# A change to a kernel

A Trainium2 kernel in Tile. Each change is traced through the code before it is run; then its result is given, and at the end why.

## The inputs

From the reference program:

~~~python
D_MODEL = 1024
BATCH = 1
SEQ = 512
DEPTH = 2
GRID_W = 64
CTX_LEN = 256
N_MIXERS = 3
EPS = 1e-6
POOL_WINDOWS = (2, 4, 8, 16)
POOL_GROUPS = 4
POOL_GW = D_MODEL // POOL_GROUPS
HEAD_DIM = 128
N_HEADS = D_MODEL // HEAD_DIM
N_KV_HEADS = N_HEADS // 2
QKV_WIDTH = (N_HEADS + 2 * N_KV_HEADS) * HEAD_DIM
ROPE_BASE = 10000.0
Q_BLOCK = 128
CHUNK = 128
GMLP_HALF = 2 * D_MODEL
GMLP_GROUPS = 8
GMLP_GW = GMLP_HALF // GMLP_GROUPS
D_FF = 4 * D_MODEL
kernel_name = "hybrid_pool_gqa_gmlp_dit_block"
_drawn_inputs = setup_inputs
def setup_inputs(seed: int = 0) -> dict:
    key = jax.random.key(seed)
    ks = jax.random.split(key, 24)
    f32 = jnp.float32
    D = D_MODEL
    nP, nA, nG = n_layers_of(0), n_layers_of(1), n_layers_of(2)
    def nrm(k, shape, s):
        return jax.random.normal(k, shape, f32) * s
    return {
        "x": nrm(ks[0], (BATCH, SEQ, D), 1.0),
        "c": nrm(ks[1], (BATCH, D), 1.0),
        "ctx": nrm(ks[2], (BATCH, CTX_LEN, D), 1.0),
        "c_ctx": nrm(ks[3], (D,), 1.0),
        "ada_w": nrm(ks[4], (DEPTH, D, 6 * D), 0.5 * D ** -0.5),
        "ada_b": nrm(ks[5], (DEPTH, 6 * D), 0.02),
        "norm_g": 1.0 + nrm(ks[6], (DEPTH, 2, D), 0.02),
        "mlp_w1": nrm(ks[7], (DEPTH, D, D_FF), D ** -0.5),
        "mlp_w2": nrm(ks[8], (DEPTH, D_FF, D), D_FF ** -0.5),
        "pool_w": nrm(ks[9], (nP, POOL_GROUPS, POOL_GW, POOL_GW), POOL_GW ** -0.5),
        "pool_scale": 1.0 + nrm(ks[10], (nP, D), 0.02),
        "attn_w_qkv": nrm(ks[11], (nA, D, QKV_WIDTH), D ** -0.5),
        "attn_w_o": nrm(ks[12], (nA, N_HEADS * HEAD_DIM, D), (N_HEADS * HEAD_DIM) ** -0.5),
        "attn_q_g": 1.0 + nrm(ks[13], (nA, HEAD_DIM), 0.02),
        "attn_k_g": 1.0 + nrm(ks[14], (nA, HEAD_DIM), 0.02),
        "gm_w_in": nrm(ks[15], (nG, D, 2 * GMLP_HALF), D ** -0.5),
        "gm_ln_g": 1.0 + nrm(ks[16], (nG, GMLP_HALF), 0.02),
        "gm_ln_b": nrm(ks[17], (nG, GMLP_HALF), 0.02),
        "gm_ws": nrm(ks[18], (nG, GMLP_GROUPS, CHUNK, CHUNK), CHUNK ** -0.5),
        "gm_bs": nrm(ks[19], (nG, GMLP_GROUPS, CHUNK), 0.02),
        "gm_w_out": nrm(ks[20], (nG, GMLP_HALF, D), GMLP_HALF ** -0.5),
        "final_g": 1.0 + nrm(ks[21], (D,), 0.02),
    }
def setup_inputs(seed=0):
    import zlib
    import numpy as np
    out = dict(_drawn_inputs(seed))
    spreads = {}
    factors = {'ctx': 5.938,
     'norm_g': 4.136,
     'pool_scale': 8.0,
     'attn_q_g': 26.809,
     'attn_k_g': 28.134,
     'final_g': 7.471}
    for name, (base, spread) in spreads.items():
        noise = np.random.default_rng([zlib.crc32(name.encode()), seed]).standard_normal(out[name].shape)
        drawn = base * np.exp(spread * noise) if base else spread * noise
        out[name] = __import__('jax').numpy.asarray(drawn.astype(out[name].dtype))
    for name, factor in factors.items():
        out[name] = (out[name] * factor).astype(out[name].dtype)
    return out
~~~

## The kernel

This version passes the check below. Parts that the changes do not touch are left out, as marked.

~~~python
import math
from contextlib import ExitStack
import concourse.bass as bass
import concourse.tile as tile
from concourse import mybir
from concourse._compat import with_exitstack
F32 = mybir.dt.float32
F32R = mybir.dt.float32r
AF = mybir.ActivationFunctionType
ALU = mybir.AluOpType
AX = mybir.AxisListType
P = 128
D = 1024
KT = D // P
SEQ = 512
CTX = 256
T = SEQ + CTX
FF = 4096
CH = 256
NCH = FF // CH
HD = 128
NH = 8
NKV = 4
EPS = 1e-6
WINDOWS = (2, 4, 8, 16)
PAD = 8
PADW = PAD + SEQ + PAD + CTX + PAD
LAT0 = PAD
CTX0 = PAD + SEQ + PAD
GRID_W = 64
PASSES = ((0, 0), (0, 1), (1, 0))
CG = 4
ADA_1 = (0, 2, 4, 5, 6, 1, 7, 3, 8, 9, 10, 11)
STRASSEN_FROM = (5, 4)
BEHIND = 600
@with_exitstack
def dit_block_kernel(ctx: ExitStack, tc: tile.TileContext, xT, cols, adab, adaw, w1, w2, wqkv, wo,
                     poolw, gvec, rope, edge, eye, out):
    nc = tc.nc
    act, dve, pool, pe = nc.scalar, nc.vector, nc.gpsimd, nc.tensor
    def sb(stack, name, bufs):
        return stack.enter_context(tc.tile_pool(name=name, bufs=bufs))
# ... lines 43 to 51 left out
    mm, aux = (ctx.enter_context(tc.tile_pool(name=n, bufs=b, space=bass.MemoryType.PSUM))
# ... lines 53 to 58 left out
    def new(p, shape, dt, tag, bufs=None):
        uid[0] += 1
        kw = {"bufs": bufs} if bufs else {}
        return p.tile(shape, dt, tag=tag, name=f"{tag}{uid[0]}", **kw)
    def ps_mm():
        return new(mm, [P, 1024], F32, "mm")
    def ps_aux():
        return new(aux, [P, 512], F32, "aux")
    def hilo(hi, lo, src, lo_eng=dve):
        act.activation(hi, src, AF.Copy)
        lo_eng.tensor_tensor(lo, src, hi.bitcast(F32), op=ALU.subtract)
    ident = const.tile([P, P], F32, tag="ident", name="ident")
    nc.sync.dma_start(ident, eye)
    pcol = const.tile([P, 8, KT], F32, tag="pcol", name="pcol")
    nc.sync.dma_start(pcol, cols)
    h_lat = big.tile([P, KT, SEQ], F32, tag="h_lat", name="h_lat")
    h_ctx = big.tile([P, KT, CTX], F32, tag="h_ctx", name="h_ctx")
    praw = (praws, [P, 1024], F32, "praw")
    ada_acc = ada_r = None
    edges = pp.tile([P, 4, 2, PAD], F32, tag="edges", name="edges")
# ... lines 79 to 82 left out
    bcol = pp.tile([P, 2, 48], F32, tag="bcol", name="bcol")
# ... lines 84 to 88 left out
    pw = pp.tile([P, KT, 256], F32, tag="pw", name="pw")
# ... lines 90 to 95 left out
    ones_r = const.tile([P, P], F32R, tag="ones", name="ones")
# ... lines 97 to 100 left out
    neghalf = const.tile([P, 8], F32, tag="neghalf", name="neghalf")
    pool.memset(neghalf, -0.5)
    mod = [const.tile([P, 48, 2], F32, tag=f"mod{i}", name=f"mod{i}") for i in range(2)]
    dve.tensor_copy(mod[1], bcol[:, 1].unsqueeze(2).to_broadcast([P, 48, 2]))
    am = [[const.tile([P, KT, 2], F32, tag=f"am{i}{j}", name=f"am{i}{j}") for j in range(2)] for i in range(2)]
    gp = const.tile([P, KT, 2], F32, tag="gp", name="gp")
    s_f = const.tile([P, KT, 2], F32, tag="s_f", name="s_f")
# ... lines 108 to 115 left out
    dve.tensor_copy(s_w[:, :, :2], s_f)
    def load_w(src, lo_eng=dve, ring=None, raw=None):
        t = new(wp, [P, 2, 1024], F32R, "w")
        if raw is None:
            raw = new(*(ring or (raws, [P, 1024], F32, "raw")))
            nc.sync.dma_start(raw, src)
        hilo(t[:, 0], t[:, 1], raw, lo_eng)
        return t
    def a_scale(i, j, k0, k1):
        ns = 1 if i and j else 2
        g = pcol[:, 2 * i + j, k0:k1].unsqueeze(2).to_broadcast([P, k1 - k0, ns])
        s = (1 + 3 * j) * 8
        dve.scalar_tensor_tensor(am[i][j][:, k0:k1, :ns], mod[i][:, s + k0 : s + k1, :ns], 1.0, g, op0=ALU.add, op1=ALU.mult)
    def ada_done(i, b):
        k0 = 4 * (b % 2)
        if b // 2 in (1, 4):
            a_scale(i, b // 2 // 3, k0, k0 + 4)
        if i == 0 and b // 2 == 2:
            g = pcol[:, 4, k0 : k0 + 4].unsqueeze(2).to_broadcast([P, 4, 2])
            dve.tensor_tensor(gp[:, k0 : k0 + 4], mod[0][:, 16 + k0 : 20 + k0], g, op=ALU.mult)
    def ada0_block(b):
        ada0_done(b, ada0_products(b))
    def ada0_products(b):
        ps = ps_aux()
        for u in range(4):
            if (b, u) in ((5, 3), (9, 3)):
                t = new(mc, [P, 1024], F32, "mc")
                nc.sync.dma_start(t, adaw[0, b, u])
            elif b in landing:
                t = landing[b][:, u]
                nc.sync.dma_start(t, adaw[0, b, u])
            elif early:
                t = early.pop(0)
            else:
                t = new(*praw)
                nc.sync.dma_start(t, adaw[0, b, u])
            for kk in range(2):
                kt = 2 * u + kk
                o = kt % CG * (P // CG)
                pe.matmul(ps[o : o + P // CG, :512], s_w[:, kt], t[:, kk * 512 : kk * 512 + 512],
                          start=kt < CG, stop=kt >= KT - CG)
        row = new(sc, [P, 512], F32, "sc")
        act.activation(row, ps[:, :512], AF.Copy)
        return row
    def ada0_done(b, row):
        pt = ps_aux()
        for c in range(4):
            pe.transpose(pt[:, c * P : c * P + P], row[:, c * P : c * P + P], ident)
        tmp = new(sm, [P, 4, 2], F32, "sm8")
        sums = pt.rearrange("p (c j s) -> p c s j", c=4, j=CG)[:, :, :2]
        dve.tensor_reduce(tmp, sums, axis=AX.X, op=ALU.add)
        bias = bcol[:, 0, 4 * b : 4 * b + 4].unsqueeze(2).to_broadcast([P, 4, 2])
        dve.tensor_tensor(mod[0][:, 4 * b : 4 * b + 4], tmp, bias, op=ALU.add)
        ada_done(0, b)
    def ada1_block(b):
# ... lines 171 to 186 left out
        for s in streams:
            r = ada_r
            hilo(r[0], r[1], acc[:, s])
            ps = ps_aux()
            for x in range(2):
                pe.matmul(ps, ones_r, r[x], start=x == 0, stop=x == 1)
            row = new(sc, [1, 512], F32, "sc")
            act.activation(row, ps[:1], AF.Copy)
            rows.append(row)
        yield
        for s, row in zip(streams, rows):
            pt = ps_aux()
            for c in range(4):
                pe.transpose(pt[:, c : c + 1], row[:, c * P : c * P + P], ident[:1, :1])
            x = mod[1][:, 4 * b : 4 * b + 4, s]
            dve.tensor_tensor(x, pt[:, :4], x, op=ALU.add)
        ada_done(1, b)
    def hs(k0, k1, c0, n):
        if c0 < SEQ:
            return h_lat[:, k0:k1, c0 : c0 + n]
        return h_ctx[:, k0:k1, c0 - SEQ : c0 - SEQ + n]
    def new_m(name, ctx_too=True):
        parts = [[big.tile([P, KT, SEQ], F32R, tag=t, name=f"{name}_{t}") for t in ("m_hi", "m_lo")]]
        if ctx_too:
            parts.append([[mc.tile([P, 4, CTX], F32R, tag="mc", name=f"{name}_c{x}{i}") for i in range(2)] for x in range(2)])
        return parts
    def ms(m, x, k, c0, n):
        if c0 < SEQ:
            return m[0][x][:, k, c0 : c0 + n]
        k0, k = (k.start // 4, slice(k.start % 4, (k.stop - 1) % 4 + 1)) if isinstance(k, slice) else (k // 4, k % 4)
        return m[1][x][k0][:, k, c0 - SEQ : c0 - SEQ + n]
    def squares(acc, k, w, c0, n, place=None, eng=dve):
        if acc is None:
            acc = new(accp[0], [P, w, n], F32, accp[1]) if place is None else place
            act.activation(acc, hs(k, k + w, c0, n), AF.Square)
        else:
            sq = new(sc, [P, w, n], F32, "sc")
            act.activation(sq, hs(k, k + w, c0, n), AF.Square)
            eng.tensor_tensor(acc, acc, sq, op=ALU.add)
        return acc
    def all_squares(c0, n, place=None, k1=KT):
        acc, w = None, 512 // n if place is None else place.shape[1]
        for k in range(0, k1, w):
            acc = squares(acc, k, w, c0, n, place)
        return acc
    def rstd_cols(n, accs, ps):
        m = n // P
        sums = [acc[:, j] for acc in accs for j in range(acc.shape[1])]
        for i in range(m):
            for j, x in enumerate(sums):
                pe.matmul(ps[:, i : i + 1], x[:, i * P : i * P + P], ones[:, :1], start=j == 0, stop=j == len(sums) - 1)
        var = new(sm, [P, m], F32, "sm8")
        dve.tensor_scalar(var, ps[:, :m], 1.0 / D, EPS, op0=ALU.mult, op1=ALU.add)
        rr = new(sm, [P, m], F32, "sm8")
        pool.tensor_tensor(rr, var, neghalf[:, :m], op=ALU.pow)
        return rr
    def spread_rstd(n, accs, bank=None):
        ps, o = (ps_aux(), 256) if bank else (ps_mm(), 512)
        rr = rstd_cols(n, accs, ps)
        return spread(rr, n, ps[:, o : o + n])
    def spread(rr, n, ps):
        for i in range(n // P):
            pe.matmul(ps[:, i * P : i * P + P], rr[:, i : i + 1].to_broadcast([P, P]), ident, start=True, stop=True)
        return ps
    def rstd(c0, n, acc=None, place=None, bank=None):
        ps = spread_rstd(n, [all_squares(c0, n) if acc is None else acc], bank)
        rb = new(rbp[0], [P, n], F32, rbp[1]) if place is None else place
        act.activation(rb, ps, AF.Copy)
        return rb
    def modulated(i, j, ranges, m, both=True):
        for k in range(0, KT, 2):
            for c0, n, rb in ranges:
                s = 0 if c0 < SEQ else 1
                w = 512 // n
                for k0 in range(k, k + 2, w):
                    t = new(sc, [P, w, n], F32, "sc")
                    dve.tensor_tensor(t, hs(k0, k0 + w, c0, n), rb.unsqueeze(1).to_broadcast([P, w, n]), op=ALU.mult)
                    for x in range(w):
                        a, b = am[i][j][:, k0 + x, s : s + 1], mod[i][:, 24 * j + k0 + x, s : s + 1]
                        if not both or (k0 + x) % 2 == 0:
                            act.activation(t[:, x], t[:, x], AF.Identity, scale=a, bias=b)
                        else:
                            dve.tensor_scalar(t[:, x], t[:, x], a, b, op0=ALU.mult, op1=ALU.add)
                    hilo(ms(m, 0, slice(k0, k0 + w), c0, n), ms(m, 1, slice(k0, k0 + w), c0, n), t)
            yield
    def norm_steps(i, j, c0, n, m, acc=None, place=None, bank=None):
        rb = rstd(c0, n, acc, place, bank)
        yield
        yield from modulated(i, j, [(c0, n, rb)], m)
    def step(steps):
        while steps:
            try:
                next(steps[0])
                return
            except StopIteration:
                steps.pop(0)
    def run(*steps):
        steps = list(steps)
        while steps:
            step(steps)
    def add_gated(dt, ps, gate, c0, n):
        s = 0 if c0 < SEQ else 1
        h = hs(dt, dt + 1, c0, n)[:, 0]
        dve.scalar_tensor_tensor(h, ps, gate[:, dt, s : s + 1], h, op0=ALU.mult, op1=ALU.add)
    def blocks_of(ranges):
        for c0, n in ranges:
            while n > 0:
                k = min(n, 512 - c0 % 512)
                yield c0, k
                c0, n = c0 + k, n - k
    def m1_chunk(ws, outs, m, groups):
        n = max(c + n for rs in groups for c, n in rs)
        pss = []
        for _ in range(0, len(ws), 1024 // n):
            ps = ps_mm()
            pss.extend(ps[:, i * n : i * n + n] for i in range(1024 // n))
        for ranges in groups:
            for w, ps in zip(ws, pss):
                for k in range(KT):
                    for wx in range(2):
                        lhs = w[:, wx, k * P : k * P + P]
                        for ax in range(2 - wx):
                            for c0, cn in blocks_of(ranges):
                                pe.matmul(ps[:, c0 : c0 + cn], lhs, ms(m, ax, k, c0, cn),
                                          start=k + wx + ax == 0, stop=k == KT - 1 and wx == 1)
        m1_done(outs, pss)
    def m1_done(outs, pss):
        for a, ps in zip(outs, pss):
            n = ps.shape[1]
            r = new(rp, [P, T], F32, "r")[:, :n]
            act.activation(r, ps, AF.Relu)
            hi = a[:, 0, :n]
            act.activation(hi, r, AF.Square)
            act.activation(r, r, AF.Square)
            dve.tensor_tensor(a[:, 1, :n], r, hi.bitcast(F32), op=ALU.subtract)
    def strassen_inputs(m, xs, tmp, cuts):
        def quarter(i, j):
            return [m[0][x][:, 4 * i : 4 * i + 4, 256 * j : 256 * j + 256] for x in range(2)]
        def total(dst, a, b, op):
            s, e = (new(tmp[0], [P, 4, 256], F32, tmp[1]) for _ in range(2))
            with tc.high_priority(offset=-BEHIND):
                for o, x in ((s, 0), (e, 1)):
                    dve.tensor_tensor(o, a[x].bitcast(F32), b[x].bitcast(F32), op=op)
                dve.tensor_tensor(s, s, e, op=ALU.add)
                hilo(dst[0], dst[1], s)
        b11, b12, b21, b22 = (quarter(i, j) for i in range(2) for j in range(2))
        b7, b6, b1 = ([t[:, x] for x in range(2)] for t in xs)
        sums = ((b7, b21, b22, ALU.add), (b6, b11, b12, ALU.add), (b1, b11, b22, ALU.add),
                (b12, b12, b22, ALU.subtract), (b21, b21, b11, ALU.subtract))
        def steps(todo):
            for x in todo:
                total(*x)
                yield
        return (b22, b12, b21, b11, b7, b6, b1), [steps(sums[i:j]) for i, j in zip((0,) + cuts, cuts + (5,))]
    def m1_strassen(raw, inputs, a, op, m=None):
        op = op()
        a11, a12, a21, a22 = (raw[:, i, 512 * j : 512 * j + 512] for i in range(2) for j in range(2))
        ps, px, py = ps_mm(), ps_aux(), ps_aux()
        places = [ps[:, i * 256 : i * 256 + 256] for i in range(4)] + [px[:, :256], px[:, 256:], py[:, :256]]
        parts = [(a11, a12, ALU.add, -1), (a11, None, None, 1), (a22, None, None, 1), (a21, a22, ALU.add, -1),
                 (a12, a22, ALU.subtract, 1), (a21, a11, ALU.subtract, 1), (a11, a22, ALU.add, 1)]
        if m:
            parts += [(a12, None, None, 1), (a21, None, None, 1)]
        got = []
        for n, (x, y, how, sign) in enumerate(parts):
            w = op(n)
            got.append(w)
            if y is not None:
                t = new(sc, [P, 512], F32, "sc")
                pool.tensor_tensor(t, x, y, op=how)
                x = t
            if sign > 0:
                hilo(w[:, 0], w[:, 1], x, pool if n == 6 else dve)
            else:
                act.activation(w[:, 0], x, AF.Copy, scale=-1.0)
                dve.scalar_tensor_tensor(w[:, 1], x, -1.0, w[:, 0].bitcast(F32), op0=ALU.mult, op1=ALU.subtract)
            if n < 7:
                for k in range(4):
                    for wx in range(2):
                        for ax in range(2 - wx):
                            pe.matmul(places[n], w[:, wx, k * P : k * P + P], inputs[n][ax][:, k],
                                      start=k + wx + ax == 0, stop=k == 3 and wx == 1)
        q = ps.rearrange("p (q n) -> p q n", q=4)
        t = new(sc, [P, 2, 256], F32, "sc")
        act.activation(t, q[:, 0::3], AF.Copy)
        c, d = (new(rp, [P, T], F32, "r")[:, :512].rearrange("p (q n) -> p q n", q=2) for _ in range(2))
        dve.tensor_tensor(c, q[:, 1:3], t, op=ALU.subtract)
        for i in range(2):
            dve.tensor_tensor(d[:, i], q[:, 2 - i], t[:, i], op=ALU.add)
        dve.tensor_tensor(d, d, px.rearrange("p (q n) -> p q n", q=2), op=ALU.add)
        dve.tensor_tensor(d, d, py[:, :256].unsqueeze(1).to_broadcast([P, 2, 256]), op=ALU.add)
        blocks = a.rearrange("p t x (b n) -> p (t x b) n", n=256)
        todo = [(c, c, 1, 5), (d, d, 0, 7)]
        if m:
            pc = ps_aux()
            for t, ws in enumerate(((got[1], got[7]), (got[8], got[2]))):
                for k in range(KT):
                    for wx in range(2):
                        for ax in range(2 - wx):
                            pe.matmul(pc[:, t * 256 : t * 256 + 256], ws[k // 4][:, wx, k % 4 * P : k % 4 * P + P],
                                      ms(m, ax, k, SEQ, CTX), start=k + wx + ax == 0, stop=k == KT - 1 and wx == 1)
            todo.append((new(sc, [P, 2, 256], F32, "sc"), pc.rearrange("p (q n) -> p q n", q=2), 2, 6))
        for r, src, o, stride in todo:
            hi, lo = (blocks[:, o + x : o + x + stride + 1 : stride] for x in (0, 3))
            act.activation(r, src, AF.Relu)
            act.activation(hi, r, AF.Square)
            act.activation(r, r, AF.Square)
            dve.tensor_tensor(lo, r, hi.bitcast(F32), op=ALU.subtract)
    beside = []
    def m2_chunk(ws, a, gate, ranges, side=None, start=(), at=6, each=None):
        blocks = list(blocks_of(ranges))
        for dt in range(KT):
            if dt in (4, 7):
                step(beside)
            if side is not None:
                if dt == at:
                    side.extend(start)
                step(side)
            if dt % 4 < 2:
                ps = ps_mm()
                places = [ps[:, c0 % SEQ + i * SEQ : c0 % SEQ + i * SEQ + n] for i, (c0, n) in enumerate(blocks)]
            else:
                places = [ps_aux()[:, :n] for _, n in blocks]
            for t in range(2):
                for wx in range(2):
                    lhs = ws[t][:, wx, dt * P : dt * P + P]
                    for ax in range(2 - wx):
                        for ps, (c0, n) in zip(places, blocks):
                            pe.matmul(ps, lhs, a[:, t, ax, c0 : c0 + n], start=t + wx + ax == 0,
                                      stop=t == 1 and wx == 1)
            for ps, (c0, n) in zip(places, blocks):
                add_gated(dt, ps, gate, c0, n)
            if each:
                each(dt)
    def mlp(i, m, total, last, first=None, between=None, ahead=None, strassen=None, acts=(), ws=()):
        gate = mod[i][:, 40:48]
        prev, acts, sides = None, list(acts), []
        for c in range(NCH):
            w2s = ()
            if prev is not None and 5 <= c < NCH - 1:
                w2s = [load_w(w2[i, 2 * c - 2 + t]) for t in range(2)]
            if not acts:
                several = 2 if first and c == 0 else 1
                acts = [new(ap_, [P, 2, 2, T], F32R, "act") for _ in range(several)]
                if strassen and c > 1 and c >= strassen[0]:
                    raw = strassen[2]()
                    for t in range(2):
                        nc.sync.dma_start(raw[:, t], w1[i, 2 * c + t])
                    m1_strassen(raw, inputs, acts[0], strassen[3], m if total > SEQ else None)
                    ws = ()
                else:
                    ws = ws or [load_w(w1[i, 2 * c + t]) for t in range(2 * several)]
                outs = [a[:, t] for a in acts for t in range(2)]
                if not ws:
                    pass
                elif several > 1:
                    m1_chunk(ws, outs, m, first)
                else:
# ... lines 445 to 455 left out
            if prev is not None:
                side = [sides.pop(0)] if sides else []
                m2_chunk(w2s or [load_w(w2[i, 2 * c - 2 + t]) for t in range(2)], prev, gate, [(0, total)], side)
                run(*side)
            prev = a
        wa, wb = ([load_w(w2[i, 2 * c + t]) for t in range(2)] for c in (NCH - 2, NCH - 1))
        (rng, each, after), rest = last[0], last[1:]
        m2_chunk(wa, prev, gate, [rng])
# ... lines 464 to 468 left out
        after = ()
# ... lines 470 to 474 left out
    bands = pp.tile([P, 4, 3, P + 2 * PAD], F32, tag="bands", name="bands")
    steps = [pp.tile([P, P + 4 * PAD], F32, tag=f"step{i}", name=f"step{i}") for i in range(3)]
    for z in (0, P + 2 * PAD):
        pool.memset(steps[0][:, z : z + 2 * PAD], 0.0)
    dve.tensor_copy(steps[0][:, 2 * PAD : 2 * PAD + P], ident)
    cur, lo_, hi_ = steps[0], 0, P + 4 * PAD
# ... lines 481 to 494 left out
                dve.scalar_tensor_tensor(dst, src, 1.0 / win, steps[0][:, o : o + dst.shape[1]], op0=ALU.mult, op1=ALU.subtract)
    segs = ((0, 0, SEQ), (1, SEQ, CTX))
    by_hand = ExitStack()
    by_hand.enter_context(tc.manual_schedule(engines={mybir.EngineType.PE}))
    turned = [big.tile([P, 4, D], F32, tag=t, name=f"turned_{t}") for t in ("m_hi", "m_lo")]
    accs = [None, None]
    for k in range(0, KT, 2):
        for s, c0, n in segs:
            ps = ps_aux() if s else ps_mm()
            for i in range(n // P):
                for kk in range(2):
                    pe.transpose(ps[:, i * 256 + kk * P : i * 256 + kk * P + P], hs(k + kk, k + kk + 1, c0 + i * P, P)[:, 0], ident)
            dst, src = turned[s][:, : n // P, k * P : k * P + 256], ps.rearrange("p (i c) -> p i c", c=256)
            if s:
                dve.tensor_copy(dst, src)
                accs[s] = squares(accs[s], k, 2, c0, n)
            else:
                act.activation(dst, src, AF.Copy)
                for kk in range(2):
                    accs[s] = squares(accs[s], k + kk, 1, c0, n)
    for s, c0, n in segs:
        rr = rstd_cols(n, [accs[s]], ps_aux())
        for i in range(n // P):
            t = turned[s][:, i]
            if i % 2:
                act.activation(t, t, AF.Copy, scale=rr[:, i : i + 1])
            else:
                dve.tensor_scalar(t, t, rr[:, i : i + 1], None, op0=ALU.mult)
    pooled = {}
    def pool_tile(k):
        g = k // 2
        if k % 2:
            places = [ps_aux(), ps_aux()[:, :CTX]]
        else:
            ps = ps_mm()
            places = [ps[:, :SEQ], ps[:, SEQ:T]]
        w = WINDOWS[g] // 2
        for s, c0, n in segs:
            for i in range(n // P):
                e = 1 if i == 0 else 2 if i == n // P - 1 else 0
                a = PAD if e == 1 else PAD + 1 - w
                b = PAD + P if e == 2 else PAD + P + w
                o = i * P - PAD
                pe.matmul(places[s][:, o + a : o + b], turned[s][:, i, k * P : k * P + P], bands[:, g, e, a:b],
                          start=i == 0, stop=i == n // P - 1, skip_group_check=True)
        return k, places
    def scaled(k, places):
        if k % 2 == 0:
            pooled[k // 2] = new(ap_, [P, 2, 2, T], F32R, "act")
        for s, c0, n in segs:
            hi, lo = (pooled[k // 2][:, k % 2, x, c0 : c0 + n] for x in range(2))
            a = am[0][0][:, k, s : s + 1]
            act.activation(hi, places[s], AF.Copy, scale=a)
            dve.scalar_tensor_tensor(lo, places[s], a, hi.bitcast(F32), op0=ALU.mult, op1=ALU.subtract)
    aw = [new(wp, [P, KT, 256], F32R, "w") for _ in range(2)]
    for k in range(0, KT, 4):
        hilo(aw[0][:, k : k + 4], aw[1][:, k : k + 4], pw[:, k : k + 4])
    accs = [None, None]
    def mix(dt):
        ps = ps_mm()
        for n, (kc, (wx, ax)) in enumerate((kc, p) for kc in range(2) for p in PASSES):
            lhs = aw[wx][:, dt // 2 * 2 + kc, dt % 2 * P : dt % 2 * P + P]
            for s, c0, w in segs:
                pe.matmul(ps[:, c0 : c0 + w], lhs, pooled[dt // 2][:, kc, ax, c0 : c0 + w], start=n == 0, stop=n == 5)
        return ps
    tails = []
    def mixed(dt, ps):
        for s, c0, n in segs:
            add_gated(dt, ps[:, c0 : c0 + n], gp, c0, n)
            if dt < KT - 1:
                accs[s] = squares(accs[s], dt, 1, c0, n, eng=pool)
            else:
                tails.append(new(sc, [P, 1, n], F32, "sc"))
                act.activation(tails[s], hs(dt, dt + 1, c0, n), AF.Square)
    row = ada0_products(2)
    tile0 = pool_tile(0)
    ada0_done(2, row)
    scaled(*tile0)
    scaled(*pool_tile(1))
    row = ada0_products(4)
    scaled(*pool_tile(2))
    ada0_done(4, row)
    scaled(*pool_tile(3))
    for dt in range(8):
        ps = mix(dt)
        if dt == 0:
            row = ada0_products(3)
        elif dt == 3:
            row = ada0_products(5)
        mixed(dt, ps)
        if dt in (1, 2, 3, 4):
            tile = pool_tile(dt + 3)
            if dt == 1:
                ada0_done(3, row)
            elif dt == 3:
                ada0_done(5, row)
            scaled(*tile)
        if dt == 4:
            for b, tag in ((6, "m_hi"), (8, "m_lo")):
                landing[b] = big.tile([P, 4, D], F32, tag=tag, name=f"block{b}")
            ws = [load_w(w1[0, t]) for t in range(2)]
        if dt == 5:
            row = ada0_products(7)
        elif dt == 6:
            ada0_done(7, row)
    row = ada0_products(6)
    by_hand.enter_context(tc.manual_schedule(engines={mybir.EngineType.DVE, mybir.EngineType.Activation}))
    stats = ps_aux()
    rrs = [rstd_cols(n, [accs[s], tails[s]], stats[:, 4 * s : 4 * s + n // P]) for s, _, n in segs]
    ada0_done(6, row)
    row = ada0_products(8)
    rbs = [spread(rrs[s], n, ps_aux()[:, :n]) for s, _, n in segs]
    ada0_done(8, row)
    m = new_m("m")
    units = [u for k in range(0, KT, 2) for u in ((0, k, 1), (0, k + 1, 1), (1, k, 2))]
    act0 = new(ap_, [P, 2, 2, T], F32R, "act")
    pss = [ps_mm()[:, :T] for _ in range(2)]
    held = {}
    def normed(u):
        s, k, w = units[u]
        _, c0, n = segs[s]
        t = held[u] = new(sc, [P, w, n], F32, "sc")
        if s:
            dve.tensor_tensor(t, hs(k, k + w, c0, n), rbs[s].unsqueeze(1).to_broadcast([P, w, n]), op=ALU.mult)
        else:
            dve.scalar_tensor_tensor(t[:, 0], hs(k, k + 1, c0, n)[:, 0], am[0][1][:, k, :1], rbs[s], op0=ALU.mult, op1=ALU.mult)
    def moved(u):
        s, k, w = units[u]
        _, c0, n = segs[s]
        t, hi = held[u], ms(m, 0, slice(k, k + w), c0, n)
        if s:
            for x in range(w):
                act.activation(t[:, x], t[:, x], AF.Identity, scale=am[0][1][:, k + x, 1:2], bias=mod[0][:, 24 + k + x, 1:2])
            act.activation(hi, t, AF.Copy)
        else:
            act.activation(hi, t, AF.Identity, bias=mod[0][:, 24 + k, :1])
    def used(u):
        s, k0, w = units[u]
        _, c0, n = segs[s]
        k = slice(k0, k0 + w)
        t, hi, lo = held.pop(u), ms(m, 0, k, c0, n).bitcast(F32), ms(m, 1, k, c0, n)
        if s:
            dve.tensor_tensor(lo, t, hi, op=ALU.subtract)
        else:
            dve.scalar_tensor_tensor(lo, t, mod[0][:, 24 + k0, :1], hi, op0=ALU.add, op1=ALU.subtract)
        for k in range(k0, k0 + w):
            for wt, ps in zip(ws, pss):
                for wx in range(2):
                    for ax in range(2 - wx):
                        pe.matmul(ps[:, c0 : c0 + n], wt[:, wx, k * P : k * P + P], ms(m, ax, k, c0, n),
                                  start=k + wx + ax == 0, stop=k == KT - 1 and wx == 1)
    for u in range(len(units) + 2):
        if u < len(units):
            normed(u)
        if 0 < u <= len(units):
            moved(u - 1)
        if u > 1:
            used(u - 2)
        if u == 1:
            last = ada0_products(9)
        elif u == 3:
            ada0_done(9, last)
    ws = [load_w(w1[0, 2 + t]) for t in range(2)]
    by_hand.close()
    m1_done([act0[:, t] for t in range(2)], pss)
    def rest_of_shift():
        rest = s_w[:, :, :2]
        dve.tensor_tensor(rest, mod[0][:, :KT], mod[0][:, :KT], op=ALU.subtract)
        ps = ps_aux()
        for kc in range(2):
            for g in range(4):
                o = g * (P // CG)
                pe.matmul(ps[o : o + P // CG, :256], s_w[:, 2 * g + kc], pw[:, 2 * g + kc], start=kc == 0, stop=kc == 1)
        row = new(sc, [P, 256], F32, "sc")
        act.activation(row, ps[:, :256], AF.Copy)
        pt = ps_aux()
        for d in range(2):
            pe.transpose(pt[:, d * P : d * P + P], row[:, d * P : d * P + P], ident)
        left = new(sm, [P, 4, 2, 2], F32, "sm16", 2)
        dve.tensor_tensor(left, pt[:, :256].rearrange("p (d g s) -> p g d s", d=2, g=4)[:, :, :, :2],
                          gp.rearrange("p (g d) s -> p g d s", d=2), op=ALU.mult)
        for k in range(KT):
# ... lines 677 to 679 left out
    def between0(c):
        if c == 0:
            ada0_block(10)
            ada0_block(11)
        if c == 1:
            ada0_block(0)
            ada0_block(1)
            rest_of_shift()
        if 2 <= c < 14:
            beside.append(ada1_block(ADA_1[c - 2]))
            step(beside)
    parts = {}
    def lazy_m(name, ctx_too):
        if name not in parts:
            parts[name] = new_m(name, ctx_too)
        return parts[name]
    spot = {}
    def to_attn(c0, n):
        def place():
            if c0 not in spot:
                if c0 == SEQ:
                    spot[c0] = new(mc, [P, 2, 2, n], F32, "mc")
                else:
                    t = new(ap_, [P, 4, 2, n], F32, "act")
                    spot[0], spot[256] = t[:, :2], t[:, 2:]
            return spot[c0]
        def each(dt):
            if dt % 2:
                squares(place()[:, 0] if dt > 1 else None, dt - 1, 2, c0, n, place()[:, 0])
        def after():
            yield from norm_steps(1, 0, c0, n, lazy_m("a", True), place()[:, 0], place()[:, 1, 0])
# ... lines 711 to 713 left out
    def strassen0(m):
# ... lines 715 to 718 left out
        xs = [xsp.tile([P, 2, 4, 256], F32R, tag=f"xs{i}", name=f"xs0{i}") for i in range(3)]
        praw = (raws, [P, 1024], F32, "raw")
        ada_acc = new(mc, [P, 2, 512], F32, "mc")
        ada_r = [xsp.tile([P, 512], F32R, tag=f"ada{x}", name=f"ada{x}") for x in range(2)]
        def op():
            got = {}
            def tile_of(n):
                for key, pair in (("a", (1, 2)), ("b", (7, 8))):
                    if n in pair:
                        if key not in got:
                            got[key] = new(wp, [P, 2, 2, 512], F32R, "w")
                        return got[key][:, n - pair[0]]
                return new(opp, [P, 2, 512], F32R, "op")
            return tile_of
        return STRASSEN_FROM[0], strassen_inputs(m, xs, (opp, "op"), (0, 1, 3)), lambda: new(rawp, [P, 2, 1024], F32, "pair"), op
    norm = mlp(0, m, T, last, between=between0, strassen=strassen0, acts=[act0], ws=ws, ahead=lambda: kws.extend(load_w(wqkv[u]) for u in range(2)))
    am_ = lazy_m("a", True)
    scope.close()
# ... lines 737 to 739 left out
    kk = kvp.tile([P, 2, NKV, T], F32R, tag="k", name="k")
    v = kvp.tile([P, 2, 6, NKV * HD], F32R, tag="v", name="v")
    tabs = big.tile([P, 4, 4, HD], F32, tag="h_ctx", name="tabs")
    scale = HD ** -0.5
    def project(ws, ps, width, tt):
        for k in range(KT):
            u, o = k * width // 1024, k * width % 1024
            for ax in range(2):
                lhs = ms(am_, ax, k, tt * P, P)
                for wx in range(2 - ax):
                    pe.matmul(ps, lhs, ws[u][:, wx, o : o + width], start=k + ax + wx == 0, stop=k == KT - 1 and ax == 1)
    def inv_rms(x, n):
        sq = new(sc, [P, n, HD], F32, "sc")
        ss = new(sm, [P, n], F32, "sm8")
        for i in range(n):
            act.activation(sq[:, i], x[:, i], AF.Square, accum_out=ss[:, i : i + 1])
        dve.tensor_scalar(ss, ss, 1.0 / HD, EPS, op0=ALU.mult, op1=ALU.add)
        rr = new(sm, [P, n], F32, "rr", 4)
        pool.tensor_tensor(rr, ss, neghalf[:, :n], op=ALU.pow)
        return rr
    def rotated(ps, kind, t0, t, h):
        x = new(sc, [P, t, h, HD], F32, "sc")
        y = new(sc, [P, t, h, HD], F32, "sc")
        cos, sin = (tabs[:, 2 * kind + i, t0 : t0 + t] for i in range(2))
        p = ps.rearrange("p (t h c) -> p t h c", t=t, h=h)
        dve.tensor_tensor(x, p, cos.unsqueeze(2).to_broadcast([P, t, h, HD]), op=ALU.mult)
        for i, o in ((0, 64), (64, 0)):
            dve.tensor_tensor(y[:, :, :, i : i + 64], p[:, :, :, o : o + 64],
                              sin[:, :, i : i + 64].unsqueeze(2).to_broadcast([P, t, h, 64]), op=ALU.mult)
        dve.tensor_tensor(x, x, y, op=ALU.add)
        return x
    def k_tile(ws, tt):
# ... lines 772 to 786 left out
        hi, lo = (kk[:, i, :, tt * P : tt * P + P] for i in range(2))
        hilo(hi, lo, pt.rearrange("p (h t) -> p h t", h=NKV))
    def v_tile(ws, tt):
        ps = ps_aux()
        project(ws, ps, NKV * HD, tt)
        hilo(v[:, 0, tt], v[:, 1, tt], ps)
    def q_steps(ws, half, key):
        ps = ps_aux()
# ... lines 795 to 798 left out
        sr = new(sm, [P, 2, 4], F32, "sr", 4)
        pool.tensor_scalar(sr[:, 0], rr, scale, None, op0=ALU.mult)
        pool.tensor_scalar(sr[:, 1], rr, -scale, None, op0=ALU.mult)
        x = rotated(ps, 0, 2 * half, 2, 2)
        yield
# ... lines 804 to 807 left out
        q = new(mc, [P, 2, 2, 256], F32R, "mc")
        hilo(q[:, 0], q[:, 1], pt.rearrange("p (h t) -> p h t", h=2))
        qs[key] = (q, sr)
    def scores(g, half, i, st):
        j, qq = i // 2, i % 2
        q, sr = qs[g, half]
        c = 2 * qq + j
        ps = ps_mm()
        for n, (qx, kx) in enumerate(PASSES):
            lhs = q[:, qx, j, qq * P : qq * P + P]
            pe.matmul(ps[:, :SEQ], lhs, kk[:, kx, g, :SEQ], start=n == 0, stop=n == 2)
            pe.matmul(ps[:, SEQ:T], lhs, kk[:, kx, g, SEQ:], start=n == 0, stop=n == 2)
        mx = new(sm, [P, 1], F32, "mx")
        dve.tensor_reduce(mx, ps[:, :T], axis=AX.X, op=ALU.max)
        nb = new(sm, [P, 1], F32, "nb")
        dve.tensor_tensor(nb, mx, sr[:, 1, c : c + 1], op=ALU.mult)
        pr = new(rp, [P, T], F32, "r")
        rs = new(sm, [P, 1], F32, "rs")
        act.activation(pr, ps[:, :T], AF.Exp, scale=sr[:, 0, c : c + 1], bias=nb, accum_out=rs)
        ri = new(sm, [P, 1], F32, "ri")
        dve.reciprocal(ri, rs)
        dve.tensor_scalar(pr, pr, ri, None, op0=ALU.mult)
        st[i] = pr
    def turn(i, st):
        if i % 2 == 0:
            st["pT", i // 2] = new(ap_, [P, 2, 6, 256], F32R, "act")
        pT, pr, qq = st["pT", i // 2], st.pop(i), i % 2
        for b in range(2):
            pt = ps_aux()
            for k in range(3):
                o = (3 * b + k) * P
                pe.transpose(pt[:, k * P : k * P + P], pr[:, o : o + P], ident)
            hi, lo = (pT[:, x, 3 * b : 3 * b + 3, qq * P : qq * P + P] for x in range(2))
            hilo(hi, lo, pt[:, : 3 * P].rearrange("p (k q) -> p k q", k=3))
    def values(g, j, st):
        if j == 0:
            st["o"] = new(mc, [P, 2, 2, 256], F32R, "mc")
        o, pT = st["o"], st.pop(("pT", j))
        po = ps_aux()
        for px in range(2):
            for k in range(6):
                for vx in range(2 - px):
                    pe.matmul(po[:, :256], v[:, vx, k, g * HD : g * HD + HD], pT[:, px, k],
                              start=k + vx + px == 0, stop=k == 5 and px == 1)
        hilo(o[:, 0, j], o[:, 1, j], po[:, :256])
    def out_steps(half, o, ws, after):
        c0 = half * 256
        for dt in range(KT):
            ps = ps_aux()
            for ax in range(2):
                for j in range(2):
                    for wx in range(2 - ax):
                        pe.matmul(ps[:, :256], ws[j][:, wx, dt * P : dt * P + P], o[:, ax, j],
                                  start=j + wx + ax == 0, stop=j == 1 and ax == 1)
            add_gated(dt, ps[:, :256], mod[1][:, 16:24], c0, 256)
            if dt % 3 == 2:
                yield
        if after:
            yield
            yield from after(c0, 256)
    def to_mlp(c0, n):
        return norm_steps(1, 1, c0, n, lazy_m("m2", False), bank=c0 > 0)
    TILES = (4, 5, 0, 1, 2, 3)
    ws = kws + [load_w(wqkv[u]) for u in range(2, 4)]
    angles = new(raws, [P, 2, 4, HD], F32, "raw")
    nc.sync.dma_start(angles, rope)
    grow = new(raws, [P, 4, HD], F32, "raw")
    nc.sync.dma_start(grow, gvec)
    gk = const.tile([P, HD], F32, tag="gk", name="gk")
    nc.sync.dma_start(gk, gvec[:, 2])
    for x in (2, 3, 0, 1):
        dve.tensor_tensor(tabs[:, x], angles[:, x % 2], grow[:, x].unsqueeze(1).to_broadcast([P, 4, HD]), op=ALU.mult)
    def q_fill(g, ws):
        return [q_steps(ws, half, (g, half)) for half in range(2)]
    qs = {}
    ks = [k_tile(ws, tt) for tt in TILES]
    for n, x in enumerate(ks):
        next(x)
        if n > 1:
            run(ks[n - 2])
        next(x)
        for _ in range(1 + 2 * (n > 0)):
            step(norm)
    run(ks[4])
    prev = ks[5]
    fill = q_fill(0, [load_w(wqkv[8 + u]) for u in range(2)])
    ws = []
    for n in range(2):
        next(fill[n])
        next(fill[n])
        run(prev)
        next(fill[n])
        prev = fill[n]
        ws.extend(load_w(wqkv[4 + 2 * n + u]) for u in range(2))
    st, late, pend, wos = {}, [], [], None
    for n, tt in enumerate(TILES):
        v_tile(ws, tt)
        run(prev)
        if n in (2, 4):
            scores(0, 0, n // 2 - 1, st)
    fill = []
    for n in range(8 * NKV):
        g, half, i = n // 8, n // 4 % 2, n % 4
        if i == 0 and half == 0 and g + 1 < NKV:
            fill = q_fill(g + 1, [load_w(wqkv[8 + 2 * (g + 1) + u], pool) for u in range(2)])
        if 0 < n < 8 * NKV - 1:
            scores((n + 1) // 8, (n + 1) // 4 % 2, (n + 1) % 4, st)
        if i < 2 or g == NKV - 1:
            step(late)
            step(late)
        elif i == 2:
            step(fill[:1])
            step(fill[:1])
        if i == 1 and n > 1:
            run(*prev)
        if half == 0 and i == 1:
            wos = [load_w(wo[2 * g + j], (dve, pool)[j]) for j in range(2)]
        if pend:
            pend.pop()()
        turn(i, st)
        def pair_done(g=g, half=half, i=i, ws=wos):
            values(g, i // 2, st)
            if i == 3:
                late.append(out_steps(half, st["o"], ws, to_mlp if g == NKV - 1 else None))
        if i % 2:
            pend.append(pair_done)
        if i == 3:
            prev, fill = fill[:1], fill[1:]
    pend.pop()()
    run(*late)
    scope.close()
    scope = ExitStack()
    accp, rbp = (sb(scope, "ss", 2), "ss"), (rp, "r")
    fin = sb(scope, "fin", 2)
    xsp = sb(scope, "xs", 1)
    def strassen1(m):
        def op():
            spare = new(big, [P, 2, 2, 512], F32R, "h_ctx")
            return lambda n: new(mc, [P, 2, 512], F32R, "mc") if n < 5 else spare[:, n - 5]
        xs = [xsp.tile([P, 2, 4, 256], F32R, tag=f"xs{i}", name=f"xs{i}") for i in range(3)]
        return STRASSEN_FROM[1], strassen_inputs(m, xs, (mc, "mc"), (1, 3)), lambda: new(fin, [P, 2, 1024], F32, "fin"), op
    def finish(c0, n):
        got = {}
        def each(dt):
            if dt == 0:
                got["t"] = new(fin, [P, KT, n], F32, "fin")
            got["acc"] = squares(got.get("acc"), dt, 1, c0, n)
        def after():
            rb, t, eng = spread_rstd(n, [got["acc"]]), got["t"], dve
            for k in range(KT):
                act.activation(t[:, k], hs(k, k + 1, c0, n)[:, 0], AF.Copy, scale=pcol[:, 5, k : k + 1])
            if c0 == 0:
                src, rb, eng = rb, new(rp, [P, n], F32, "r"), pool
                act.activation(rb, src, AF.Copy)
            for k in range(0, KT, 2):
                eng.tensor_tensor(t[:, k : k + 2], t[:, k : k + 2], rb.unsqueeze(1).to_broadcast([P, 2, n]), op=ALU.mult)
                nc.sync.dma_start(out[:, k : k + 2, c0 : c0 + n], t[:, k : k + 2])
                yield
        return (c0, n), each, after()
    run(*mlp(1, lazy_m("m2", False), SEQ, [finish(0, 256), finish(256, 256)], first=[[(0, 256)], [(256, 256)]], strassen=strassen1))
    scope.close()
def _col(a):
    import numpy as np
    a = np.asarray(a)
    return np.moveaxis(a.reshape(a.shape[:-1] + (a.shape[-1] // P, P)), -1, 0)
def _halves(a):
    return a.reshape(a.shape[:-1] + (-1, 2, 2, 32)).swapaxes(-3, -2).reshape(a.shape)
def arrays_of(inputs):
    import numpy as np
    x, ctx = np.asarray(inputs["x"])[0], np.asarray(inputs["ctx"])[0]
    xt = np.concatenate([x, ctx], 0).T.reshape(KT, P, T).transpose(1, 0, 2)
    ng = np.asarray(inputs["norm_g"])
    cols = np.stack([ng[0, 0], ng[0, 1], ng[1, 0], ng[1, 1], np.asarray(inputs["pool_scale"])[0],
                     np.asarray(inputs["final_g"]), np.asarray(inputs["c"])[0], np.asarray(inputs["c_ctx"])])
    adaw = np.asarray(inputs["ada_w"]).reshape(2, 4, 2, P, 12, 512).transpose(0, 4, 1, 3, 2, 5).reshape(2, 12, 4, P, 1024)
    w1 = np.asarray(inputs["mlp_w1"]).reshape(2, KT, P, FF // P, P).transpose(0, 3, 2, 1, 4).reshape(2, FF // P, P, D)
    w2 = np.asarray(inputs["mlp_w2"]).reshape(2, FF // P, P, D)
    wq = np.asarray(inputs["attn_w_qkv"])[0]
    wq = np.concatenate([_halves(wq[:, : D + 512]), wq[:, D + 512 :]], 1)
    units = []
    for o, width in [(D, 512), (D + 512, 512)] + [(256 * g, 256) for g in range(NKV)]:
        n = 1024 // width
        w = wq[:, o : o + width].reshape(KT // n, n, P, width).transpose(0, 2, 1, 3)
        units.extend(w.reshape(KT // n, P, 1024))
    wg = np.stack(units)
    wo = np.asarray(inputs["attn_w_o"])[0].reshape(NH, HD, D)
    pw = np.asarray(inputs["pool_w"])[0].reshape(4, 2, P, 256).transpose(2, 0, 1, 3).reshape(P, 2048)
    qg, kg = (_halves(np.asarray(inputs[n])[0]) for n in ("attn_q_g", "attn_k_g"))
    gvec = np.broadcast_to(np.stack([qg, np.roll(qg, 64), kg, np.roll(kg, 64)]), (P, 4, HD))
    half = HD // 2
    f = np.float32
    inv = np.power(f(10000.0), -np.arange(0, half, 2, dtype=f) / f(half), dtype=f)
    pos = np.arange(SEQ)
    ang = [(pos // GRID_W).astype(f)[:, None] * inv, (pos % GRID_W).astype(f)[:, None] * inv]
    cos = np.concatenate([np.cos(a) for a in ang for _ in range(2)], 1)
    sin = np.concatenate([s * np.sin(a) for a in ang for s in (f(-1), f(1))], 1)
    rope = _halves(np.stack([cos, sin])).reshape(2, 4, P, HD).transpose(2, 0, 1, 3)
    edge = np.ones((4, 2, PAD), f)
    for g, w in enumerate(WINDOWS):
        for i in range(PAD):
            edge[g, 0, i] = w / min(w, i + w // 2)
            edge[g, 1, i] = w / min(w, PAD - i + w // 2)
    edge = np.broadcast_to(edge, (P, 4, 2, PAD))
    got = [xt, _col(cols), _col(inputs["ada_b"]), adaw, w1, w2, wg, wo, pw, gvec, rope, edge, np.eye(P, dtype=f)]
    return [np.ascontiguousarray(a, dtype=f) for a in got]
def kernel(**inputs):
# ... lines 1014 to 1018 left out
    for i, a in enumerate(arrays_of(inputs)):
        named[f"in_{i}_dram"] = a
        args.append(nc.dram_tensor(f"in_{i}_dram", a.shape, F32, kind="ExternalInput").ap())
    args.append(nc.dram_tensor("out_0_dram", (P, KT, SEQ), F32, kind="ExternalOutput").ap())
# ... lines 1023 to 1028 left out
~~~

## The check

Each version is built for the chip and then run in the instruction-level simulator with its race detector on. The run must end, and the outputs must be finite and agree with the reference within bounds. A version can fail by a data race, a semaphore race, a deadlock, NaN or inf, wrong values, a read of memory that it has not written, or a refusal by the build. The simulator fills memory that was never written with NaN and refuses most reads of bytes that still belong to an earlier tile. Tile gives a tile its slot at its first write; tiles of one tag take their slots in the order in which the code first writes them, while other ready work may be reordered; a deadlock over slots is found when the kernel is built.

## Change 1, to the kernel above

~~~diff
--- before.py
+++ after.py
@@ -339,7 +339,7 @@
                 yield
         return (b22, b12, b21, b11, b7, b6, b1), [steps(sums[i:j]) for i, j in zip((0,) + cuts, cuts + (5,))]
     def m1_strassen(raw, inputs, a, op, m=None):
-        op = op()
+        op, eng = op(), pool if m else dve
         a11, a12, a21, a22 = (raw[:, i, 512 * j : 512 * j + 512] for i in range(2) for j in range(2))
         ps, px, py = ps_mm(), ps_aux(), ps_aux()
         places = [ps[:, i * 256 : i * 256 + 256] for i in range(4)] + [px[:, :256], px[:, 256:], py[:, :256]]
@@ -353,10 +353,10 @@
             got.append(w)
             if y is not None:
                 t = new(sc, [P, 512], F32, "sc")
-                pool.tensor_tensor(t, x, y, op=how)
+                eng.tensor_tensor(t, x, y, op=how)
                 x = t
             if sign > 0:
-                hilo(w[:, 0], w[:, 1], x, pool if n == 6 else dve)
+                hilo(w[:, 0], w[:, 1], x, eng if n == 6 else dve)
             else:
                 act.activation(w[:, 0], x, AF.Copy, scale=-1.0)
                 dve.scalar_tensor_tensor(w[:, 1], x, -1.0, w[:, 0].bitcast(F32), op0=ALU.mult, op1=ALU.subtract)
@@ -577,18 +577,15 @@
     scaled(*pool_tile(3))
     for dt in range(8):
         ps = mix(dt)
-        if dt == 0:
-            row = ada0_products(3)
-        elif dt == 3:
-            row = ada0_products(5)
+        if dt in (0, 3):
+            row = ada0_products(3 + 2 * (dt > 0))
+        elif dt == 4:
+            ada0_done(5, row)
         mixed(dt, ps)
+        if dt == 1:
+            ada0_done(3, row)
         if dt in (1, 2, 3, 4):
-            tile = pool_tile(dt + 3)
-            if dt == 1:
-                ada0_done(3, row)
-            elif dt == 3:
-                ada0_done(5, row)
-            scaled(*tile)
+            scaled(*pool_tile(dt + 3))
         if dt == 4:
             for b, tag in ((6, "m_hi"), (8, "m_lo")):
                 landing[b] = big.tile([P, 4, D], F32, tag=tag, name=f"block{b}")
@@ -909,7 +906,7 @@
     for n in range(8 * NKV):
         g, half, i = n // 8, n // 4 % 2, n % 4
         if i == 0 and half == 0 and g + 1 < NKV:
-            fill = q_fill(g + 1, [load_w(wqkv[8 + 2 * (g + 1) + u], pool) for u in range(2)])
+            fill = q_fill(g + 1, [load_w(wqkv[8 + 2 * (g + 1) + u]) for u in range(2)])
         if 0 < n < 8 * NKV - 1:
             scores((n + 1) // 8, (n + 1) // 4 % 2, (n + 1) % 4, st)
         if i < 2 or g == NKV - 1:
@@ -921,7 +918,7 @@
         if i == 1 and n > 1:
             run(*prev)
         if half == 0 and i == 1:
-            wos = [load_w(wo[2 * g + j], (dve, pool)[j]) for j in range(2)]
+            wos = [load_w(wo[2 * g + j]) for j in range(2)]
         if pend:
             pend.pop()()
         turn(i, st)
~~~

### Trace

1. Inventory of the diff, in order.
 - Hunk 1, `m1_strassen`: `op, eng = op(), pool if m else dve` names an engine.
 - Hunk 2, same function: the `sc` sum `t` and the `n == 6` low half of `w` move to `eng`.
 - Hunk 3, the `for dt in range(8)` loop: `ada0_products(3)`/`(5)` are chosen by arithmetic. `ada0_done(5, row)` moves from dt 3 to dt 4, before `mixed`. `ada0_done(3, row)` moves ahead of `pool_tile(4)`. The name `tile` vanishes. Touched are PSUM tags `aux` and `mm`, tiles `sc` and `sm8`, and `mod[0]`, `am[0][0]`, `gp`.
 - Hunk 4: `load_w(wqkv[...])` loses its `pool` argument, so `lo_eng` is DVE.
 - Hunk 5: both `load_w(wo[...])` calls take DVE.

2. Hunk 1 parse. The right side is the tuple `(op(), (pool if m else dve))`, since a conditional binds tighter than the comma. `op()` yields `tile_of` in layer 0 and the lambda in layer 1, both called later as `op(n)`. The caller passes `m if total > SEQ else None`. In layer 0 total is T = 768, and `m` is the list from `new_m`, with two parts, hence truthy: `eng` is `pool`, exactly the old engine. In layer 1 total is 512, so `m` is None and `eng` is `dve`. Only layer 1 changes.

3. Hunk 2 operands. Is `dve.tensor_tensor(t, x, y, op=how)` legal? `x` and `y` are 512-column slices of `raw`, a [P, 2, 1024] F32 tile of pool `fin`; `t` is a [P, 512] F32 `sc` tile. All are SBUF and start at partition 0, so the two-quadrant hazard that the Trainium skill's VectorE page describes does not arise. The ops are add and subtract, in fp32. For n = 6, `hilo(..., dve)` is the same call already made for n = 1, 2, 4 and 5, with an F32R low half in `spare`. Both operands stay in SBUF.

4. Does moving these to DVE lose an ordering? `raw` is filled by two `nc.sync.dma_start` calls, `t` is read by ACT (`act.activation(w[:, 0], x, ...)`) and by DVE. Tile records these accesses per tile and emits the waits, whichever engine writes. For t followed by a DVE reader on the same engine, the skill's VectorE page warns that its drain does not make a read after write safe without a semaphore. Here the hi copy on ACT stands between: the DVE subtract reads `hi`, which ACT makes only after `t` is complete, and Tile tracks the dependency on `t` as well.

5. Could layer 1 deadlock over slots, with DVE now writing `t`? First writes of `sc` come in code order: seven parts, of which n = 0, 3, 4, 5, 6 take a `t`, then the later [P, 2, 256] tile. That sequence is unchanged, and `mc` tiles (`s`, `e`, and `w` for n < 5) keep theirs. Each `t` dies at its hi and lo writes, which need only `w`. `w` slots are freed by matmuls into `places`. None of these releases depends on a later `t`. `by_hand` closed long before in the text, so no fixed DVE order applies here. The low-priority `total` steps on DVE are still ready work that may be issued while a `t` waits. No cycle results.

6. Hunk 3, which blocks are made and consumed. dt 0: `3 + 2 * False` = 3. dt 3: `3 + 2 * True` = 5. dt 1: `ada0_done(3, row)` with row 3. dt 4: `ada0_done(5, row)` with row 5; `row` is not rebound between. dt 5 makes row 7, and dt 6 consumes it. Each block is finished once, with its own row.

7. Are the values there before use? Block 3 has b // 2 = 1 and k0 = 4, so it writes `am[0][0][:, 4:8]`. The first reader is `scaled(4)`, in dt 1 after `ada0_done(3)`; `scaled(0..3)` read columns 0 to 3. Block 5 has b // 2 = 2 and k0 = 4, so it writes `gp[:, 4:8]` from `mod[0][:, 20:24]`. The first reader is `add_gated(4, ..., gp, ...)` inside `mixed(4)`. Is the move to dt 4 too late? The branch `elif dt == 4: ada0_done(5, row)` stands above `mixed(dt, ps)` in the same trip, so the program order that Tile tracks still has the write first. Had it followed `mixed`, the gate would have been unwritten.

8. PE order is manual here; is there a circular wait? Around dt 3 to 4 PE now does: mix(3), products(5), pool_tile(6), mix(4), transposes of row 5, pool_tile(7). The transposes wait for ACT's copy of the products(5) bank, which needs only matmuls already issued. mix(4) needs `pooled[2]`, from `scaled(4)` and `scaled(5)` in dt 1 and 2, all earlier. Its `mm` bank stays until `mixed(4)`, which waits for `gp` and so for the transposes; these need an `aux` bank, not an `mm` one. pool_tile(6)'s `mm` is released by `scaled(6)`, which needs `am` column 6, ready since block 3. At dt 1: mix(1), transposes of row 3, pool_tile(4). mixed(1) uses `gp` column 1, from block 4 before the loop, and pool_tile(4) reads `turned` only. The chain always points backward.

9. Slot sequences. `aux` before: ps5, pt5, then pool_tile(7)'s two; after: the same, since pool_tile(6) and mix(4) take `mm`. At dt 1 `aux` is pt3 alone, followed by pool_tile(5)'s two at dt 2. `mm`: mix(1), tile 4, mix(2) and mix(3), tile 6, mix(4), unchanged. `sc`: row 5, then two squares of mixed(3), then previously done(5), now done(5) still before the squares of mixed(4). The row thus outlives no extra `sc` tile. `sm8` order is unchanged too. The pool buffer counts are in left-out lines, but no sequence differs.

10. `landing` tiles under `m_hi`/`m_lo` are still made after `scaled(*pool_tile(7))` in dt 4, past the last read of `turned`. The dropped local `tile` had no other printed reader in the loop.

11. Hunks 4 and 5. `hilo(t[:, 0], t[:, 1], raw, dve)` subtracts in SBUF, the default form used by the first `wqkv` loads. Tags `w` and `raw` are allocated in the same order. `wos` still gets two tiles for `ws[j]`. Arithmetic is identical.

12. Weighing. The riskiest access is `gp[:, 4:8]` read by `mixed(4)`, closed by `ada0_done(5, row)` above `mixed(dt, ps)`. Next is the PE order around mix(4), shown acyclic. Every engine move keeps formula and operands legal. Lines left out, such as pool sizes and `ada1_block`, are not touched. A pass is the forecast.

Verdict before the run: it passes the check (chance of passing: 93 in 100).

### Result

The version passed the check. It also gave the right result on a Trainium2 chip.

## Why change 1 passed

A near version read memory that it had not written, or went out of bounds:

~~~text
RuntimeError: Attempt to read data for sbuf tensor gp_141 (id: 28) accessed memory that's uninitialized
~~~

From that version to this one:

~~~diff
--- before.py
+++ after.py
@@ -580,9 +580,9 @@
         if dt in (0, 3):
             row = ada0_products(3 + 2 * (dt > 0))
+        elif dt == 4:
+            ada0_done(5, row)
         mixed(dt, ps)
         if dt == 1:
             ada0_done(3, row)
-        elif dt == 4:
-            ada0_done(5, row)
         if dt in (1, 2, 3, 4):
             scaled(*pool_tile(dt + 3))
~~~

The place most easily broken is the gate `gp[:, 4:8]`. In block 5, `b // 2 == 2` and `k0 = 4`, so `ada0_done(5, row)` is its only writer, through `ada_done`. Columns 0 to 3 of the gate come from block 4, before the loop. The first reader of columns 4 to 7 is `mixed(4, ps)`, where `add_gated` takes `gate[:, dt, s : s + 1]` with dt = 4.

The changed code calls `ada0_done(5, row)` in the `elif dt == 4` branch above `mixed(dt, ps)`, so the write is earlier in program order and Tile has a dependency to track. The old kernel was protected by making the call in dt 3.

The near version differs only in that branch, placed after `mixed(dt, ps)`. Its run stopped with "sbuf tensor gp_141" and "memory that's uninitialized". The message names no instruction; likely it was the gate read of `mixed(4)`, the first to reach column 4. Tile orders accesses by code order, so it cannot supply a write that stands later.

Block 3 holds too: `ada0_done(3, row)` writes `am[0][0][:, 4:8]` before `scaled(4)` reads column 4. The engine moves put legal fp32 SBUF operands on DVE with the same arithmetic.

The deciding rule comes from the code and the message: the write must precede the first read in code order.

The trace in hindsight. The forecast was right. Step 7 decided it: `gp[:, 4:8]` is written by block 5 and first read by `mixed(4)`, and the step said that a call after `mixed` would leave the gate unwritten, which the near run confirms. One statement is false. Step 8 says "pool_tile(4) reads `turned` only", but its matmul also reads `bands[:, g, e, a:b]`; that tile is built before the loop, so the acyclic order stands. The pass settles the slot and manual-order doubts of steps 5, 8 and 9 for this build, though the buffer counts behind step 9 are in left-out lines.

To carry over. When a call that fills part of a shared tile is moved to a later trip of an unrolled loop, find the first trip that reads those columns and check that the call stands above that read within the trip.
